# A change to a kernel

A Trainium2 kernel in raw Bass. Each change is traced through the code before it is run; then its result is given, and at the end why.

## The inputs

From the reference program:

~~~python
D_MODEL = 1024
BATCH = 1
SEQ = 256
DEPTH = 1
N_MEM = 256
N_HEADS_A = 8
HEAD_DIM_A = 64
WIDTH_A = N_HEADS_A * HEAD_DIM_A
DILATED_PATTERNS = ((128, 1), (512, 4), (2048, 16))
N_HEADS_B = 8
QK_NOPE_DIM = 64
QK_ROPE_DIM = 32
V_DIM_B = 64
WIDTH_B = N_HEADS_B * V_DIM_B
Q_LORA_RANK = 256
KV_LORA_RANK = 128
ROPE_THETA = 10000.0
MIX_WIDTH = WIDTH_A + WIDTH_B
IN_PROJ_WIDTH = 3 * WIDTH_A + Q_LORA_RANK + KV_LORA_RANK + QK_ROPE_DIM
NUM_BUCKETS = 32
MAX_DISTANCE = 1024
N_HEADS_MEM = 4
HEAD_DIM_MEM = D_MODEL // N_HEADS_MEM
N_EXPERTS = 32
TOP_K = 4
D_EXPERT = D_MODEL
SWIGLU_LIMIT = 7.0
SWIGLU_ALPHA = 1.702
EXPERT_BLOCK = 256
Q_BLOCK = 128
EPS = 1e-6
NEG_INF = -1e30
kernel_name = "hybrid_dilated_mla_moe_encoder"
_drawn_inputs = setup_inputs
def setup_inputs(seed: int = 0) -> dict:
    key = jax.random.key(seed)
    ks = jax.random.split(key, 32)
    f32 = jnp.float32
    L = DEPTH
    def nrm(k, shape, scale):
        return jax.random.normal(k, shape, f32) * scale
    def gain(k, shape):
        return 1.0 + 0.05 * jax.random.normal(k, shape, f32)
    x = nrm(ks[0], (BATCH, SEQ, D_MODEL), 1.0)
    mem = nrm(ks[1], (BATCH, N_MEM, D_MODEL), 1.0)
    positions = (jnp.arange(SEQ, dtype=jnp.int32)[None, :]
                 + jax.random.randint(ks[2], (BATCH, 1), 0, 1024, dtype=jnp.int32))
    return {
        "x": x,
        "mem": mem,
        "positions": positions,
        "g_mix": gain(ks[3], (L, D_MODEL)),
        "w_in": nrm(ks[4], (L, D_MODEL, IN_PROJ_WIDTH), D_MODEL ** -0.5),
        "g_q_a": gain(ks[5], (L, Q_LORA_RANK)),
        "w_q_b": nrm(ks[6], (L, Q_LORA_RANK, N_HEADS_B * (QK_NOPE_DIM + QK_ROPE_DIM)), Q_LORA_RANK ** -0.5),
        "g_kv_a": gain(ks[7], (L, KV_LORA_RANK)),
        "w_kv_b": nrm(ks[8], (L, KV_LORA_RANK, N_HEADS_B * (QK_NOPE_DIM + V_DIM_B)), KV_LORA_RANK ** -0.5),
        "rel_bias": nrm(ks[9], (NUM_BUCKETS, N_HEADS_A), 0.5),
        "g_out_a": gain(ks[10], (L, WIDTH_A)),
        "g_out_b": gain(ks[11], (L, WIDTH_B)),
        "w_o": nrm(ks[12], (L, MIX_WIDTH, D_MODEL), MIX_WIDTH ** -0.5),
        "g_xattn": gain(ks[13], (L, D_MODEL)),
        "g_mem": gain(ks[14], (L, D_MODEL)),
        "w_mq": nrm(ks[15], (L, D_MODEL, D_MODEL), D_MODEL ** -0.5),
        "w_mkv": nrm(ks[16], (L, D_MODEL, 2 * D_MODEL), D_MODEL ** -0.5),
        "w_mo": nrm(ks[17], (L, D_MODEL, D_MODEL), D_MODEL ** -0.5),
        "g_moe": gain(ks[18], (L, D_MODEL)),
        "w_router": nrm(ks[19], (L, D_MODEL, N_EXPERTS), D_MODEL ** -0.5),
        "b_router": nrm(ks[20], (L, N_EXPERTS), 0.01),
        "w_gate_up": nrm(ks[21], (L, N_EXPERTS, D_MODEL, 2 * D_EXPERT), D_MODEL ** -0.5),
        "b_gate_up": nrm(ks[22], (L, N_EXPERTS, 2 * D_EXPERT), 0.02),
        "w_down": nrm(ks[23], (L, N_EXPERTS, D_EXPERT, D_MODEL), D_EXPERT ** -0.5),
        "b_down": nrm(ks[24], (L, N_EXPERTS, D_MODEL), 0.02),
        "g_final": gain(ks[25], (D_MODEL,)),
    }
def setup_inputs(seed=0):
    import zlib
    import numpy as np
    out = dict(_drawn_inputs(seed))
    spreads = {}
    factors = {'g_xattn': 3.959, 'g_mem': 2.746, 'b_gate_up': 6.829, 'b_down': 7.861, 'b_router': 3.597}
    for name, (base, spread) in spreads.items():
        noise = np.random.default_rng([zlib.crc32(name.encode()), seed]).standard_normal(out[name].shape)
        drawn = base * np.exp(spread * noise) if base else spread * noise
        out[name] = __import__('jax').numpy.asarray(drawn.astype(out[name].dtype))
    for name, factor in factors.items():
        out[name] = (out[name] * factor).astype(out[name].dtype)
    return out
~~~

## The kernel

This version passes the check below. Parts that the changes do not touch are left out, as marked.

~~~python
import concourse.bass as bass
from concourse import mybir
from contextlib import ExitStack
import numpy as np
P = 128
D = 1024
SEQ = 256
TT = SEQ // P
KC = D // P
HEADS, DH = 8, 64
WA = HEADS * DH
QL, KVL = 256, 128
ROPE, NOPE = 32, 64
DQB = NOPE + ROPE
ZW = 3 * WA + QL + KVL + ROPE
ZN = ZW // 4
MH, MDH = 4, 256
NB = 32
NE, TOPK = 32, 4
BLK = 64
NOVF = SEQ * TOPK // BLK
NITEM = NE + NOVF
ROWS = 2
SLOT = ROWS * 2048
NGU, NDN = KC // ROWS, KC // (2 * ROWS)
NCH = NGU + NDN
NSLOT = 12
LEAD = 2
PAIRED = range(7, 27)
QUARTERED = (NSLOT, NSLOT + NGU, NSLOT + NCH)
LAST_UP, LAST_DOWN = (NE - 1) * NCH + NGU - 1, NE * NCH - 1
EPS = 1e-6
NORMS = ("x", "mem", "z", "o", "h", "h2", "f")
MEANS = {"x": 1, "mem": 2, "z": 3, "o": 4, "h": 5, "h2": 6, "f": 8}
SCALES = {"x": 1, "z": 2, "h": 3, "h2": 4, "f": 6}
BIG = 4096.0
LIMIT, ALPHA = 7.0, 1.702
PATTERNS = ((128, 1), (512, 4), (2048, 16))
LARGE = (8, 15, 27, 50, 91, 166, 305, 559)
FROM = list(range(8)) + list(LARGE)
ORDER = list(range(15, 0, -1)) + [0] + list(range(17, 32))
STEPS = [-1e9] + [1 - FROM[b + 1] for b in range(14, 0, -1)] + [0] + [FROM[b - 16] for b in range(17, 32)]
C_ID = 0
C_UP = C_ID + P
C_IOTA = C_UP + P
C_EXP = C_IOTA + SEQ
C_STEP = C_EXP + NE
C_FREQ = C_STEP + 1
C_MOD = C_FREQ + ROPE // 2
C_ITEM = C_MOD + NE
C_END = C_ITEM + NITEM
G_MIX, G_X, G_MEM, G_MOE, G_OUT, G_QA, G_KVA = 0, 8, 16, 24, 32, 40, 42
G_END = 43
FRONT = 64
EXTRA = 512
# ... lines 56 to 71 left out
def encoder_kernel(nc, x, xT, mem, pos, pos_col, posk, consts, log_counts, w_in, w_q_b, w_kv_b, rel_cur, rel_prev, w_o,
# ... lines 73 to 76 left out
    ALU = mybir.AluOpType
    ACT = mybir.ActivationFunctionType
    X = mybir.AxisListType.X
    ctx = ExitStack()
    with ctx:
        def sb(name, cols, dt=f32):
            return ctx.enter_context(nc.sbuf_tensor(name, [P, cols], dt))
        ring = sb("ring", NSLOT * SLOT)
        h = sb("h", TT * D)[:, :].rearrange("p (t d) -> p t d", t=TT)
        work = sb("work", FRONT + 2048 + 2048 + EXTRA)
# ... lines 87 to 92 left out
        trig = sb("trig", 6 * 32)
        def region(r, lo, n):
            return ring[:, r * SLOT + lo:r * SLOT + lo + n]
        def col_area(lo, n):
            return work[:, FRONT + 0 + lo:FRONT + 0 + lo + n]
        def pair_area(lo, n):
            return region(11, lo, n)
        def turn_area(lo, n):
            return work[:, FRONT + 2048 + lo:FRONT + 2048 + lo + n]
        def extra_area(lo, n):
            return work[:, FRONT + 4096 + lo:FRONT + 4096 + lo + n]
        def prob_area(lo, n):
            return region(7, lo, n)
        def spl(ap, t):
            return ap.rearrange("p (t d) -> p t d", t=t)
        def slot(j):
            return region(j % NSLOT, 0, SLOT)
        def slot_pair(j):
            return region(j % NSLOT, 0, 2 * SLOT)
        def pair_first(j):
            return j // NCH in PAIRED and j % 2 == 0 and j % NSLOT < NSLOT - 1
        def pieces(j):
            return 4 if j in QUARTERED else 0 if pair_second(j) else 1
        def pair_second(j):
            return j % 2 == 1 and pair_first(j - 1)
        def loads_before(j):
            return sum(pieces(i) for i in range(j % NSLOT, j, NSLOT))
        def up_rows(j, k):
            return slot(j + k // ROWS)[:, k % ROWS * 2 * D:(k % ROWS + 1) * 2 * D]
        def down_rows(j, f):
            return slot(j + NGU + f // (2 * ROWS))[:, f % (2 * ROWS) * D:(f % (2 * ROWS) + 1) * D]
        def over(ap, shape):
            return ap.to_broadcast(shape)
        ident = cst[:, C_ID:C_ID + P]
        def win(k, lo=0, n=ZW):
            return region((8, 9, 0, 1)[k // 2], k % 2 * ZW + lo, n)
        z = spl(region(8, 0, TT * ZW), TT)
        bias = region(9, 0, TT * HEADS * SEQ).rearrange("p (t h k) -> p t h k", t=TT, h=HEADS)
        qb = spl(region(0, 0, TT * HEADS * DQB), TT)
        k96 = spl(region(0, 1536, TT * HEADS * DQB), TT)
        v_b = spl(region(0, 3072, TT * WA), TT)
        wmo = spl(ring[:, 8 * SLOT:8 * SLOT + KC * D], KC)
        def wmkv(k):
            return region((2, 3, 4, 5)[k // 2], k % 2 * 2 * D, 2 * D)
        wo = spl(ring[:, 2 * SLOT:2 * SLOT + KC * D], KC)
        wmq = spl(ring[:, 4 * SLOT:4 * SLOT + KC * D], KC)
        kT_flat = region(10, 0, KC * SEQ)
        kT_mem = spl(kT_flat, KC)
# ... lines 141 to 152 left out
        xgT = gate_s = col_area(0, 512)
        hT = sig_s = col_area(512, 512)
        o_s = col_area(1024, 512)
        xg_s = col_area(1536, 512)
# ... lines 157 to 163 left out
        bdn = turn_area(0, D)[96:96 + NE, :]
        g_row = region(NE * NCH % NSLOT, 0, D)
        spare = turn_area(0, TT * D)
        qT_a = spl(turn_area(0, 4 * SEQ), 4)
# ... lines 168 to 175 left out
        NL = 4
        NPAIR, NSET = HEADS, 3
# ... lines 178 to 188 left out
        quad = ctx.enter_context(nc.psum_tensor("quad", [P, 2048], f32))
        bank = [quad[:, 512 * i:512 * (i + 1)] for i in range(4)]
        y_banks = ctx.enter_context(nc.psum_tensor("y_banks", [P, 2048], f32))
        bank += [y_banks[:, 512 * i:512 * (i + 1)] for i in range(4)]
        score_banks = quad[:, :].rearrange("p (j g t k) -> p j g t k", j=2, g=2, t=TT)
        names = """
# ... lines 195 to 204 left out
            xg_copied xgT_mm mask_ready rank_mm gate_in gate_e gates_ready gtT_mm gtT_ready counts_ready
            chunks_used parts_used gathered xg_ready scattered hid_mm hid_ready out_copied gsel_mm gsel_ready
            pick_ready bsel_ready gtok_ready gate_ready sig_ready up_ready gu_ready hmid_ready bgu_ready
            y_done f_sq f_scaled fin_pool fin_ready
        """.split()
        S = {n: ctx.enter_context(nc.semaphore(n)) for n in names}
        ld_eighth = [ctx.enter_context(nc.semaphore(f"ld_eighth{k}")) for k in range(KC)]
        ld_mkv = [ctx.enter_context(nc.semaphore(f"ld_mkv{k}")) for k in range(KC)]
        ld_tail = {LAST_UP: ld_eighth[0:4], LAST_DOWN: ld_eighth[4:8]}
        ld_slot = [ctx.enter_context(nc.semaphore(f"ld_slot{i}")) for i in range(NSLOT)]
        def rt2(lo, n):
            return rt[:, lo:lo + TT * n].rearrange("p (t n) -> p t n", t=TT)
        lg = rt2(0, NE)
        small = turn_area(1988, 47)
# ... lines 219 to 232 left out
        first_i, last0_i, items_i = (kept[:, 288 + i:289 + i].bitcast(i32) for i in range(3))
        def st(lo, n):
            return stat[:, lo:lo + n]
        stats_of = {n: (st(16 * i, 4), st(16 * i + 4, 4), st(16 * i + 8, 4), st(16 * i + 12, 4))
                    for i, n in enumerate(NORMS)}
        nwt = st(112, 4)
        NU = 2 * HEADS * TT
# ... lines 240 to 248 left out
        WO_BANKS = (0, 1, 2, 3, 6, 4, 5, 7)
        def sums_through(c):
            return c + 1 - (c // 4 + 1)
        block = ctx.enter_context(nc.Block())
        @block.sync
        def _(sp):
# ... lines 255 to 271 left out
            for k in range(KC):
                sp.dma_start(wmkv(k), w_mkv[k * P:(k + 1) * P, :]).then_inc(ld_mkv[k], 16)
                if k == 1:
                    sp.dma_start(wqb, w_q_b.rearrange("(c p) n -> p c n", p=P)).then_inc(S["ld_lora"], 16)
                    sp.dma_start(wkvb, w_kv_b).then_inc(S["ld_lora"], 16)
            wgu = w_gate_up.rearrange("e c p n -> c p e n")
            wdn = w_down.rearrange("e c p n -> c p e n")
            def load_chunk(j):
                e, c = divmod(j, NCH)
                src = wgu[c // 2, :, e, :] if c < NGU else wdn[0, :, e, :]
                sp.dma_start(slot(j), src[:, c % 2 * SLOT:(c % 2 + 1) * SLOT]).then_inc(ld_slot[j % NSLOT], 16)
            def load_quarter(j, q, landed):
                e, c = divmod(j, NCH)
                src = wgu[c // 2, :, e, :] if c < NGU else wdn[0, :, e, :]
                lo = c % 2 * SLOT + q * D
                sp.dma_start(slot(j)[:, q * D:(q + 1) * D], src[:, lo:lo + D]).then_inc(landed, 16)
            sp.wait_ge(S["bias_mm"], 32)
            load_chunk(1)
# ... lines 290 to 303 left out
            sp.dma_start(bdn, b_down).then_inc(S["ld_late"], 16)
            load_chunk(4)
            load_chunk(5)
            sp.wait_ge(S["sm_mm"], MH * TT)
            sp.wait_ge(S["bgu_ready"], 1)
            load_chunk(6)
            sp.wait_ge(S["om_mm"], MH)
            load_chunk(7)
            load_chunk(10)
            sp.wait_ge(S["wm_mm"], 4)
            load_chunk(8)
            sp.wait_ge(S["wm_mm"], 5)
            load_chunk(9)
            sp.wait_ge(S["rt_mm"], 2)
            sp.wait_ge(S["h2_sq"], 4)
            load_chunk(11)
            def last_of(e):
                return sp.value_load(last_i[0:1, e:e + 1], min_val=0, max_val=NITEM - 1)
            def refill_in_quarters(j, lasts):
                e, c = divmod(j - NSLOT, NCH)
                for q in range(4):
                    if q < 3:
                        sp.wait_ge(S["parts_used"], lasts[e] * 6 + (3 * (c // NGU) + q + 1))
                    else:
                        slot_free(j, lasts)
                    load_quarter(j, q, ld_slot[j % NSLOT])
            def slot_free(j, lasts):
                e, c = divmod(j - NSLOT, NCH)
                sp.wait_ge(S["chunks_used"], lasts[e] * NCH + (c + 1))
            sp.wait_ge(S["counts_ready"], 1)
            lasts = {0: sp.value_load(last0_i[0:1, :], min_val=0, max_val=NITEM - 1)}
            for e in range(LEAD, NE):
                if e == LEAD + 1:
                    sp.wait_ge(S["ends_ready"], 1)
                if e > LEAD:
                    lasts = {e - LEAD: last_of(e - LEAD)}
                for j in range(e * NCH, (e + 1) * NCH):
                    if pair_first(j):
                        slot_free(j + 1, lasts)
                        src = wgu[j % NCH // 2, :, e, :] if j % NCH < NGU else wdn[0, :, e, :]
                        sp.dma_start(slot_pair(j), src).then_inc(ld_slot[j % NSLOT], 16)
                    elif j in QUARTERED:
                        refill_in_quarters(j, lasts)
                    elif j in ld_tail:
                        slot_free(j, lasts)
                        for q in range(4):
                            load_quarter(j, q, ld_tail[j][q])
                    elif not pair_second(j):
                        slot_free(j, lasts)
                        load_chunk(j)
            slot_free(NE * NCH, {NE - LEAD: last_of(NE - LEAD)})
            sp.dma_start(g_row, g_final.rearrange("(a n) -> a n", a=1).to_broadcast([P, D])).then_inc(S["ld_wr"], 16)
            for i, (t, n) in enumerate(((1, 0), (0, 1), (1, 1), (0, 0))):
                if (t, n) == (0, 1):
                    sp.wait_ge(S["fin_pool"], 1)
                else:
                    sp.wait_ge(S["fin_ready"], (1, None, 2, 3)[i])
                sp.dma_start(out[t * P:(t + 1) * P, n * 512:(n + 1) * 512], h[:, t, n * 512:(n + 1) * 512]).then_inc(S["st_out"], 16)
            sp.wait_ge(S["st_out"], 16 * 4)
        @block.scalar
        def _(act):
# ... lines 365 to 371 left out
            def root(of, n):
                ms, y0 = stats_of[of][1][:, 0:n], stats_of[of][2][:, 0:n]
                act.wait_ge(S["ms_ready"], MEANS[of])
                act.activation(y0, ms, ACT.Sqrt).then_inc(S["root_ready"], 1)
            def fetch_table(i, func):
                act.activation(stat[:, 212 + i:213 + i], stats_of["x"][3][:, 0:1], func)
# ... lines 378 to 390 left out
            for i in range(0, 8, 2):
                act.wait_ge(S["z_mm"], i + 1)
                act.activation(z[:, i // 4, (i % 4) * ZN:(i % 4 + 1) * ZN], bank[i][:, 0:ZN], ACT.Copy,
                               scale=stats_of["x"][3][:, i // 4:i // 4 + 1]).then_inc(S["z_act"], 1)
            act.wait_ge(S["z_act"], 4)
# ... lines 396 to 402 left out
            def mem_keys(j, b):
                act.wait_ge(S["kT_mm"], j + 1)
                act.activation(kT_mem[:, 2 * j:2 * j + 2, :], spl(bank[b][:, :], 2), ACT.Copy).then_inc(S["kT_ready"], 1)
            def mem_values_out(j, b):
                act.wait_ge(S["v_mm"], j + 1)
                t, n = divmod(j, 2)
                act.activation(v_mem[:, t, n * 512:(n + 1) * 512], bank[b][:, :], ACT.Copy).then_inc(S["v_ready"], 1)
            mem_keys(0, 6)
            mem_keys(1, 7)
            act.wait_ge(S["rs_ready"], SCALES["z"])
            for j in range(4):
                act.wait_ge(S["qb_mm"], j + 1)
                t, n = divmod(j, 2)
                act.activation(qb[:, t, n * 384:(n + 1) * 384], bank[j][:, 0:384], ACT.Copy,
                               scale=stats_of["z"][3][:, t:t + 1]).then_inc(S["qb_ready"], 1)
            for j in range(2):
                act.wait_ge(S["aT_mm"], j + 1)
                act.activation(qT_a[:, 2 * j:2 * j + 2, :], spl(bank[j][:, :], 2), ACT.Copy,
                               scale=-DH ** -0.5).then_inc(S["qTa_ready"], 1)
            mem_keys(2, 4)
# ... lines 423 to 425 left out
            for j in range(4):
                act.wait_ge(S["q96_mm"], j + 1)
                act.activation(qT96[0:DQB, 2 * j:2 * j + 2, :], spl(bank[j][0:DQB, :], 2), ACT.Copy,
                               scale=DQB ** -0.5).then_inc(S["q96_ready"], 1)
            for j in range(4):
                act.wait_ge(S["k96_mm"], j + 1)
                act.activation(kT96[0:DQB, 2 * j:2 * j + 2, :], spl(bank[4 + j][0:DQB, :], 2), ACT.Copy).then_inc(S["k96_ready"], 1)
            def exponentials(c):
                act.wait_ge(S["s_read"], c + 1)
                if c >= 4:
                    act.wait_ge(S["pT_mm"], c - 2)
                for g in range(2):
                    for t in range(TT):
                        u = 4 * c + 2 * g + t
                        src = score[c % NSET][:, g, t, :] if c < 4 else score_banks[:, c % 2, g, t, :]
                        ins = act.activation(score[c % NSET][:, g, t, :], src, ACT.Exp, bias=nmax[:, u:u + 1],
                                             scale=-1.0 if c < 4 else 1.0, accum_out=den[:, u:u + 1])
                ins.then_inc(S["e_ready"], 1)
            def transposed(c):
                act.wait_ge(S["pT_mm"], c + 1)
                if c >= 2:
                    act.wait_ge(S["pv_mm"], c - 1)
                act.activation(probT[:, c % 2, 0, :, :], spl(bank[4][:, :], 2), ACT.Copy).then_inc(S["pT_act"], 1)
            def pair_out(c):
                act.wait_ge(S["pv_mm"], c + 1)
                o = bank[6][:, 0:SEQ]
                act.activation(oT[:, c, :], o, ACT.Copy, scale=gain[:, G_OUT + c:G_OUT + c + 1]).then_inc(S["oT_ready"], 1)
                dst = square_s[:, c % 2, :] if c % 4 else square_sum[:, c // 4, :]
                if c >= 2 and (c - 2) % 4:
                    act.wait_ge(S["oss_pool"], sums_through(c - 2))
                act.activation(dst, o, ACT.Square).then_inc(S["osq_ready"], 1)
# ... lines 457 to 473 left out
            for j in range(4):
                act.wait_ge(S["qm_mm"], j + 1)
                act.activation(qT_m[:, 2 * j:2 * j + 2, :], spl(bank[4 + j][:, :], 2), ACT.Copy,
                               scale=MDH ** -0.5).then_inc(S["qm_ready"], 1)
            def mem_transposed(v):
                act.wait_ge(S["pmT_mm"], v + 1)
                if v >= 2:
                    act.wait_ge(S["om_mm"], v - 1)
                act.activation(probT_m[:, v % 2, :, :], spl(bank[2 + v % 2][:, :], 2), ACT.Copy).then_inc(S["pmT_ready"], 1)
            def mem_out(v):
                act.wait_ge(S["om_mm"], v + 1)
                act.activation(oT_m[:, 2 * v:2 * v + 2, :], spl(bank[4 + v % 2][:, :], 2), ACT.Copy).then_inc(S["om_ready"], 1)
            act.wait_ge(S["rs_ready"], SCALES["h"])
            for u in range(MH * TT):
# ... lines 488 to 490 left out
                act.activation(prob_m[:, u % NL, :], bank[(0, 1, 6, 7)[u % 4]][:, 0:SEQ], ACT.Exp, bias=nm8[:, u:u + 1],
                               scale=stats_of["h"][3][:, u % TT:u % TT + 1],
                               accum_out=dn8[:, u:u + 1]).then_inc(S["em_ready"], 1)
                if u % TT == 1 and u >= 3:
                    mem_transposed(u // TT - 1)
                if u == 7:
# ... lines 497 to 501 left out
            def half_squared(t, n):
                act.wait_ge(S["h2_ready"], 2 * t + n + 1)
                act.activation(square_late[n], h[:, t, n * 512:(n + 1) * 512], ACT.Square, scale=D ** -0.5,
                               accum_out=stats_of["h2"][0][:, 2 * t + n:2 * t + n + 1]).then_inc(S["h2_sq"], 1)
            def token_root(t):
                act.wait_ge(S["ms_ready"], MEANS["h2"] + t)
                act.activation(stats_of["h2"][2][:, t:t + 1], stats_of["h2"][1][:, t:t + 1], ACT.Sqrt).then_inc(S["root_ready"], 1)
# ... lines 509 to 511 left out
                token_root(t)
            def gathered_copy(w):
                act.wait_ge(S["gathered"], w + 1)
                act.activation(xg_s, bank[2][:, :], ACT.Copy).then_inc(S["xg_copied"], 1)
            act.wait_ge(S["gate_in"], 1)
            for t in range(TT):
                act.activation(eg[:, t, :], top[:, t, 0:TOPK], ACT.Exp, bias=nmax0[:, t:t + 1],
                               accum_out=esum[:, t:t + 1])
                act.activation(ex[:, t, :], lg[:, t, :], ACT.Exp, bias=nmax0[:, t:t + 1]).then_inc(S["gate_e"], 1)
            gathered_copy(0)
            act.wait_ge(S["gtT_mm"], 1)
            act.activation(gT, bank[2][0:NE, 0:SEQ], ACT.Copy).then_inc(S["gtT_ready"], 1)
            act.wait_ge(S["counts_ready"], 1)
            items = act.value_load(items_i[0:1, :], min_val=NE, max_val=NITEM - 1)
            with act.Fori(0, items) as w:
                act.wait_ge(S["gate_ready"], w + 1)
                act.activation(sig_s, gate_s, ACT.Sigmoid, scale=ALPHA).then_inc(S["sig_ready"], 1)
                gathered_copy(w + 1)
                act.wait_ge(S["hid_mm"], w + 1)
                act.activation(hT, bank[2][:, :], ACT.Copy).then_inc(S["hid_ready"], 1)
                act.wait_ge(S["chunks_used"], w * NCH + NCH)
                act.wait_ge(S["scattered"], w + 1)
                act.activation(o_s, bank[3][:, :], ACT.Copy).then_inc(S["out_copied"], 1)
                act.wait_ge(S["gsel_mm"], w + 1)
                act.activation(gsel, bank[2][:, 0:TT * P], ACT.Copy).then_inc(S["gsel_ready"], 1)
            fetch_table(4, ACT.Sqrt)
            ss, ms, y0, rs = stats_of["f"]
            act.wait_ge(S["y_done"], 1)
            act.activation(spare[:, 0:512], bank[4][:, :], ACT.Square, scale=D ** -0.5,
                           accum_out=ss[:, 0:1]).then_inc(S["f_sq"], 1)
            act.wait_ge(S["y_done"], 2)
            act.activation(col_area(0, D), y_banks[:, D:2 * D], ACT.Square, scale=D ** -0.5,
                           accum_out=ss[:, 2:3]).then_inc(S["f_sq"], 1)
            root("f", 2)
            act.wait_ge(S["rs_ready"], SCALES["f"])
            act.activation(h[:, 0, 512:D], bank[5][:, :], ACT.Copy, scale=rs[:, 0:1]).then_inc(S["f_scaled"], 1)
        @block.gpsimd
        def _(pool):
# ... lines 550 to 563 left out
        def _(dve):
            links = [0]
            def link(ins):
                links[0] += 1
                ins.then_inc(S["vec_chain"], 1)
                dve.wait_ge(S["vec_chain"], links[0])
            def mean_square(of, n, width):
                ss, ms = stats_of[of][0][:, 0:n], stats_of[of][1][:, 0:n]
                dve.tensor_scalar(ms, ss, 1.0 / width, EPS, ALU.mult, ALU.add).then_inc(S["ms_ready"], 1)
            def refine(of, n):
                ms, y0, rs = (a[:, 0:n] for a in stats_of[of][1:4])
                nw = nwt[:, 0:n]
                dve.wait_ge(S["root_ready"], MEANS[of])
                link(dve.reciprocal(y0, y0))
                link(dve.tensor_tensor(nw, ms, y0, ALU.mult))
                link(dve.tensor_tensor(nw, nw, y0, ALU.mult))
                link(dve.tensor_scalar(nw, nw, -0.5, 1.5, ALU.mult, ALU.add))
                link(dve.tensor_tensor(rs, nw, y0, ALU.mult))
                return rs
            def with_gain(dst, src, col, n, m):
                return dve.tensor_tensor(dst, src, over(gain[:, col:col + n].unsqueeze(2), [P, n, m]), ALU.mult)
            def gained(dst, mm, ready, col, banks, tiles=range(TT)):
                for i in [2 * t + b for t in tiles for b in range(2)]:
                    t, b = divmod(i, 2)
                    dve.wait_ge(mm, i + 1)
                    with_gain(dst[:, 4 * b:4 * b + 4, t * P:(t + 1) * P], spl(bank[banks[i]][:, :], 4),
                              col + 4 * b, 4, P).then_inc(ready, 1)
# ... lines 591 to 605 left out
            def bucket_steps(half_no):
                n = SEQ // 8
                keys = posk_f[:, half_no * n:(half_no + 1) * n]
                dve.scalar_tensor_tensor(steps[half_no], over(keys.unsqueeze(2), [P, n, SEQ]), cst[:, C_STEP:C_STEP + 1],
                                         over(posrow[:, :].unsqueeze(1), [P, n, SEQ]), ALU.subtract,
                                         ALU.is_ge).then_inc(S["steps_ready"], 1)
# ... lines 612 to 663 left out
            for j in range(4):
                t, n = divmod(j, 2)
                dve.wait_ge(S["kvb_mm"], j + 1)
                src = bank[4 + j][:, :].rearrange("p (h n) -> p h n", h=4)
                kd = k96[:, t, :].rearrange("p (h n) -> p h n", h=HEADS)
                vd = v_b[:, t, :].rearrange("p (h n) -> p h n", h=HEADS)
                r = rs[:, 2 + t:3 + t]
                dve.tensor_scalar(kd[:, 4 * n:4 * n + 4, 0:NOPE], src[:, :, 0:NOPE], r, None, ALU.mult)
                dve.tensor_scalar(vd[:, 4 * n:4 * n + 4, :], src[:, :, NOPE:NOPE + DH], r, None, ALU.mult).then_inc(S["kvb_ready"], 1)
            for j in range(2):
                dve.wait_ge(S["aT_mm"], 3 + j)
# ... lines 675 to 701 left out
            def bias_out(f):
                hf, t, c = f // 16, f // 8 % 2, f % 8
                dve.wait_ge(S["bias_mm"], f + 1)
                k0 = hf * P + c * 16
                dve.tensor_reduce(bias[:, t, :, k0:k0 + 16].rearrange("p h k -> p k h"),
                                  bank[f % 4][:, 0:384].rearrange("p (k h s) -> p k h s", k=16, s=3), X,
                                  ALU.add).then_inc(S["bias_ev"], 1)
            def add_counts(hf, t):
                dve.wait_ge(S["bias_ev"], 16 * hf + 8 * t + 8)
                part_of = bias[:, t, :, hf * P:(hf + 1) * P]
                lo = t * SEQ + hf * P
                dve.tensor_tensor(part_of, part_of, over(log_m[:, lo:lo + P].unsqueeze(1), [P, HEADS, P]),
                                  ALU.subtract).then_inc(S["counts_in"], 1)
# ... lines 715 to 725 left out
            def score_minima(c):
                dve.wait_ge(S["s_mm"], c + 1)
                if c >= NSET:
                    dve.wait_ge(S["pT_mm"], c - 2)
                for g in range(2):
                    for t in range(TT):
                        u = 4 * c + 2 * g + t
                        ins = dve.tensor_tensor_reduce(score[c % NSET][:, g, t, :], score_banks[:, c % 2, g, t, :],
                                                       bias[:, t, 2 * c + g, :], 1.0, 3.0e38, ALU.add, ALU.min,
                                                       nmax[:, u:u + 1])
                ins.then_inc(S["s_read"], 1)
            def score_maxima(c):
                dve.wait_ge(S["s_mm"], c + 1)
                dve.tensor_reduce(nmax[:, 4 * c:4 * c + 4], score_banks[:, c % 2, :, :, :].rearrange("p g t k -> p (g t) k"),
                                  X, ALU.max, negate=True).then_inc(S["s_read"], 1)
            def normalise(c):
                dve.wait_ge(S["e_ready"], c + 1)
                r4 = rden[:, 4 * c:4 * c + 4]
                link(dve.reciprocal(r4, den[:, 4 * c:4 * c + 4]))
                e4 = score[c % NSET].rearrange("p g t k -> p (g t) k")
                dve.tensor_tensor(e4, e4, over(r4.unsqueeze(2), [P, 4, SEQ]), ALU.mult).then_inc(S["p_ready"], 1)
            def transposed(c):
                dve.wait_ge(S["pT_mm"], c + 1)
                if c >= 2:
                    dve.wait_ge(S["pv_mm"], c - 1)
                dve.tensor_copy(probT[:, c % 2, 1, :, :], spl(bank[5][:, :], 2)).then_inc(S["pT_vec"], 1)
# ... lines 752 to 765 left out
            def mixed_gained(t, b):
                dve.wait_ge(S["hT_mm"], 2 * t + b + 1)
                with_gain(hT_s[:, 4 * b:4 * b + 4, t * P:(t + 1) * P], spl(bank[2 * t + b][:, :], 4),
                          G_X + 4 * b, 4, P).then_inc(S["hTs_ready"], 1)
# ... lines 770 to 787 left out
            def mem_normalise(u):
                dve.wait_ge(S["em_ready"], u + 1)
                link(dve.reciprocal(rd8[:, u:u + 1], dn8[:, u:u + 1]))
                dve.tensor_scalar(prob_m[:, u % NL, :], prob_m[:, u % NL, :], rd8[:, u:u + 1], None,
                                  ALU.mult).then_inc(S["pm_ready"], 1)
# ... lines 793 to 807 left out
            def residual(j):
                t, n = divmod(j, 2)
                dve.wait_ge(S["wm_mm"], j + 1 if j < 3 else 5)
                hs = h[:, t, n * 512:(n + 1) * 512]
                dve.tensor_tensor(hs, bank[(0, 1, 6, 7)[j]][:, :], hs, ALU.add).then_inc(S["h2_ready"], 1)
            def columns(t, b):
                dve.wait_ge(S["h3T_mm"], 2 * t + b + 1)
                with_gain(h3T[t][:, 4 * b:4 * b + 4, :], spl(bank[2 + 2 * t + b][:, :], 4),
                          G_MOE + 4 * b, 4, P).then_inc(S["h3T_ready"], 1)
            def token_rs(t):
                ss, ms, y0, rs = stats_of["h2"]
                nw = nwt[:, t:t + 1]
                dve.wait_ge(S["h2_sq"], 2 * t + 2)
                dve.scalar_tensor_tensor(ms[:, t:t + 1], ss[:, 2 * t:2 * t + 1], EPS, ss[:, 2 * t + 1:2 * t + 2], ALU.add,
                                         ALU.add).then_inc(S["ms_ready"], 1)
                dve.wait_ge(S["root_ready"], MEANS["h2"] + t)
                link(dve.reciprocal(y0[:, t:t + 1], y0[:, t:t + 1]))
                link(dve.scalar_tensor_tensor(nw, ms[:, t:t + 1], y0[:, t:t + 1], y0[:, t:t + 1], ALU.mult, ALU.mult))
                link(dve.tensor_scalar(nw, nw, -0.5, 1.5, ALU.mult, ALU.add))
                dve.tensor_tensor(rs[:, t:t + 1], nw, y0[:, t:t + 1], ALU.mult).then_inc(S["rs_ready"], 1)
                dve.wait_ge(S["rs_ready"], SCALES["h2"] + t)
            def top_experts(t):
                dve.wait_ge(S["rt_mm"], t + 1)
                link(dve.scalar_tensor_tensor(lg[:, t, :], bank[t][:, 0:NE], stats_of["h2"][3][:, t:t + 1], brow, ALU.mult,
                                              ALU.add))
                link(dve.max(top[:, t, :], lg[:, t, :]))
                link(dve.max_index(topi[:, t, :], top[:, t, :], lg[:, t, :]))
                link(dve.tensor_tensor(oh[t], over(cst[:, C_EXP:C_EXP + NE].unsqueeze(1), [P, TOPK, NE]),
                                       over(topi[:, t, 0:TOPK].unsqueeze(2), [P, TOPK, NE]), ALU.is_equal))
                dve.tensor_reduce(mask_bf[:, t, :], oh[t].rearrange("p j e -> p e j"), X, ALU.max).then_inc(S["mask_ready"], 1)
                dve.wait_ge(S["mask_ready"], t + 1)
                link(dve.tensor_scalar(unset[:, t, :], mask_bf[:, t, :], BIG, -BIG, ALU.mult, ALU.add))
            def choose(e, off):
                for t in range(TT):
                    dve.tensor_scalar(pick[:, t, :], cst[:, bass.ds(off + C_IOTA, BLK)], place_e[:, t, bass.ds(e, 1)],
                                      stats_of["h2"][3][:, t:t + 1], ALU.is_equal, ALU.mult).then_inc(S["pick_ready"], 1)
            def choose_bias(e):
                dve.tensor_copy(bsel[0:96, :], over(cst[0:96, bass.ds(e + C_MOD, 1)], [96, BLK])).then_inc(S["bsel_ready"], 1)
            def gathered_out(w, parts=1):
                dve.wait_ge(S["xgT_mm"], w + 1)
                halves = gain[:, G_MOE:G_MOE + KC].rearrange("p (n c) -> p c n", n=2)
                m = 4 // parts
                for i in range(0, 4, m):
                    dve.tensor_tensor(xgT.rearrange("p (c n s) -> p c n s", c=4, n=2)[:, i:i + m, :, :],
                                      bank[3][:, :].rearrange("p (c n s) -> p c n s", c=4, n=2)[:, i:i + m, :, :],
                                      over(halves[:, i:i + m, :].unsqueeze(3), [P, m, 2, BLK]), ALU.mult).then_inc(S["xg_ready"], 1)
# ... lines 854 to 905 left out
            with dve.Fori(0, items) as w:
# ... lines 907 to 912 left out
                choose(e_nxt, off_nxt)
                dve.wait_ge(S["chunks_used"], w * NCH + 1)
                choose_bias(e_nxt)
                dve.wait_ge(S["chunks_used"], w * NCH + NGU)
                dve.tensor_scalar(gate_s, bank[0][:, :], LIMIT, None, ALU.min).then_inc(S["gate_ready"], 1)
                dve.tensor_scalar(up_s, bank[1][:, :], LIMIT, -LIMIT, ALU.min, ALU.max).then_inc(S["up_ready"], 1)
# ... lines 919 to 931 left out
            def out_scaled(t, n):
                dve.scalar_tensor_tensor(h[:, t, n * 512:(n + 1) * 512], bank[4 + 2 * t + n][:, :], rs[:, t:t + 1],
                                         g_row[:, n * 512:(n + 1) * 512], ALU.mult, ALU.mult).then_inc(S["fin_ready"], 1)
# ... lines 935 to 949 left out
        def _(pe):
            mm = pe.matmul
            def transposes(src, ready, per, done, banks, tiles=range(TT)):
                for t in tiles:
                    if ready:
                        pe.wait_ge(ready, per * (t + 1))
                    for b in range(2):
                        for j in range(4):
                            c = 4 * b + j
                            ins = pe.transpose(bank[banks[2 * t + b]][:, j * P:(j + 1) * P],
                                               src[:, t, c * P:(c + 1) * P], ident)
                        ins.then_inc(done, 1)
# ... lines 962 to 986 left out
            def mem_keys(c, b):
                for k in range(KC):
                    if c == 0:
                        pe.wait_ge(ld_mkv[k], 16)
                    ins = mm(bank[b][:, c % 2 * SEQ:(c % 2 + 1) * SEQ], wmkv(k)[:, c * P:(c + 1) * P], nT[:, k, :],
                             start=(k == 0), stop=(k == KC - 1))
                if c % 2:
                    ins.then_inc(S["kT_mm"], 1)
            def mem_values_in(t, banks):
                for n in range(2):
                    for k in range(KC):
                        ins = mm(bank[banks[n]][:, :], nT[:, k, t * P:(t + 1) * P], wmkv(k)[:, D + n * 512:D + (n + 1) * 512],
                                 start=(k == 0), stop=(k == KC - 1))
                    ins.then_inc(S["v_mm"], 1)
# ... lines 1001 to 1024 left out
            def bias_fill(f):
                hf, t, c = f // 16, f // 8 % 2, f % 8
                if f >= 4:
                    pe.wait_ge(S["bias_ev"], f - 3)
                for k in range(4):
                    ins = mm(bank[f % 4][:, 96 * k:96 * (k + 1)], steps[hf][:, 4 * c + k, t * P:(t + 1) * P], delta4[:, :],
                             start=True, stop=True)
                ins.then_inc(S["bias_mm"], 1)
# ... lines 1033 to 1087 left out
            def probs_transposed(c):
                pe.wait_ge(S["p_ready"], c + 1)
                if c >= 1:
                    pe.wait_ge(S["pT_act"], c)
                    pe.wait_ge(S["pT_vec"], c)
                for g in range(2):
                    for t in range(TT):
                        for m in range(TT):
                            ins = pe.transpose(bank[4 + g][:, m * SEQ + t * P:m * SEQ + (t + 1) * P],
                                               score[c % NSET][:, g, t, m * P:(m + 1) * P], ident)
                ins.then_inc(S["pT_mm"], 1)
# ... lines 1099 to 1111 left out
            def late_values(n, ks):
                if ks[0] == 0:
                    pe.wait_ge(S["v_ready"], n + 2)
                for k in ks:
                    ins = mm(bank[7][:, :], nT[:, k, P:2 * P], wmkv(k)[:, D + n * 512:D + (n + 1) * 512],
                             start=(k == 0), stop=(k == KC - 1))
                if ks[-1] == KC - 1:
                    ins.then_inc(S["v_mm"], 1)
            def mixed_out(j, ks=range(4)):
                t, g, n = j // 4, j // 2 % 2, j % 2
                for k in ks:
                    ins = mm(bank[WO_BANKS[j]][:, :], oT[:, 4 * g + k, t * P:(t + 1) * P],
                             wo[:, 4 * g + k, n * 512:(n + 1) * 512], start=(k == 0), stop=(k == 3))
                if ks[-1] == 3:
                    ins.then_inc(S["wo_mm"], 1)
            def mixed_columns(t, b):
                pe.wait_ge(S["h_ready"], 4 * t + 3 + b)
                for j in range(4):
                    c = 4 * b + j
                    ins = pe.transpose(bank[2 * t + b][:, j * P:(j + 1) * P], h[:, t, c * P:(c + 1) * P], ident)
                ins.then_inc(S["hT_mm"], 1)
            def mem_queries(c, ks):
                for k in ks:
                    ins = mm(bank[4 + c // 2][:, c % 2 * SEQ:(c % 2 + 1) * SEQ], wmq[:, k, c * P:(c + 1) * P], hT_s[:, k, :],
                             start=(k == 0), stop=(k == KC - 1))
                if c % 2 and ks[-1] == KC - 1:
                    ins.then_inc(S["qm_mm"], 1)
# ... lines 1139 to 1158 left out
            for j in range(2, 8):
# ... lines 1160 to 1167 left out
                if j == 7:
# ... lines 1169 to 1171 left out
                    mixed_out(j, range(2, 4))
                else:
                    mixed_out(j)
                if j == 5:
# ... lines 1176 to 1188 left out
            def mem_scores(u):
                hd, t = divmod(u, TT)
                if u < MH:
                    pe.wait_ge(S["qm_ready"], u + 1 if u >= 2 else hd + 1)
                if u in (2, 3):
                    pe.wait_ge(S["qm_ready"], 4)
# ... lines 1195 to 1201 left out
            def mem_probs(hd):
                pe.wait_ge(S["pm_ready"], 2 * hd + 2)
                if hd >= 2:
                    pe.wait_ge(S["pmT_ready"], hd - 1)
                for t in range(TT):
                    for m in range(TT):
                        ins = pe.transpose(bank[2 + hd % 2][:, m * SEQ + t * P:m * SEQ + (t + 1) * P],
                                           prob_m[:, (2 * hd + t) % NL, m * P:(m + 1) * P], ident)
                ins.then_inc(S["pmT_mm"], 1)
            def mem_values(hd):
                pe.wait_ge(S["pmT_ready"], hd + 1)
                if hd >= 2:
                    pe.wait_ge(S["om_ready"], hd - 1)
                for j in range(2):
                    for m in range(TT):
                        c = 2 * hd + j
                        ins = mm(bank[4 + hd % 2][:, j * SEQ:(j + 1) * SEQ], v_mem[:, m, c * P:(c + 1) * P],
                                 probT_m[:, hd % 2, m, :], start=(m == 0), stop=(m == TT - 1))
                ins.then_inc(S["om_mm"], 1)
# ... lines 1221 to 1232 left out
            def memory_out(j, ks):
                t, n = divmod(j, 2)
                for k in ks:
                    ins = mm(bank[(0, 1, 6, 7)[j]][:, :], oT_m[:, k, t * P:(t + 1) * P],
                             wmo[:, k, n * 512:(n + 1) * 512], start=(k == 0), stop=(k == KC - 1))
                return ins
            def columns(t, b):
                pe.wait_ge(S["h2_ready"], 2 * t + b + 1)
                for c in range(4 * b, 4 * b + 4):
                    ins = pe.transpose(bank[2 + 2 * t + b][:, c % 4 * P:(c % 4 + 1) * P], h[:, t, c * P:(c + 1) * P], ident)
                ins.then_inc(S["h3T_mm"], 1)
            def router(t, b):
                pe.wait_ge(S["h3T_ready"], 2 * t + b + 1)
                for k in range(4 * b, 4 * b + 4):
                    ins = mm(bank[t][:, 0:NE], h3T[t][:, k, :], wr[:, k, :], start=(k == 0), stop=(k == KC - 1))
                return ins
            def residual_in(t, n):
                pe.wait_ge(S["h2_ready"], 2 * t + n + 1)
                mm(bank[4 + 2 * t + n][:, :], ident, h[:, t, n * 512:(n + 1) * 512], start=True, stop=False,
                   skip_group_check=True)
# ... lines 1253 to 1276 left out
            def gather(first=False):
                for t in range(TT):
                    if first:
                        pe.wait_ge(S["pick_ready"], t + 1)
                    for n in range(2):
                        ins = mm(bank[2][n * BLK:(n + 1) * BLK, :], pick[:, t, :], h[:, t, n * 512:(n + 1) * 512],
                                 start=(t == 0), stop=(t == TT - 1))
                ins.then_inc(S["gathered"], 1)
            def gathered_columns(w):
                pe.wait_ge(S["xg_copied"], w + 1)
                for c in range(4):
                    ins = pe.transpose(bank[3][:, c * P:(c + 1) * P], xg_s[:, c * P:(c + 1) * P], ident)
                ins.then_inc(S["xgT_mm"], 1)
            def scatter(tiles=range(TT), last=False):
                for t in tiles:
                    for n in range(2):
                        lo = n * BLK
                        ins = mm(bank[4 + 2 * t + n][:, :], gsel[lo:lo + BLK, t * P:(t + 1) * P], o_s[lo:lo + BLK, :],
                                 start=False, stop=last, skip_group_check=True)
                return ins
            def biases(w):
                pe.wait_ge(S["bsel_ready"], w + 1)
                for n in range(4):
                    lo = n % 2 * BLK
                    mm(bank[n // 2][lo:lo + BLK, :], bsel[0:96, :], bgu[0:96, n * 512:(n + 1) * 512], start=True, stop=False)
            def chunk_in(j):
                if pair_second(j):
                    j -= 1
                if j not in ld_tail:
                    pe.wait_ge(ld_slot[j % NSLOT], 16 * (loads_before(j) + pieces(j)))
            def quarter_in(j, q):
                if j in ld_tail:
                    pe.wait_ge(ld_tail[j][q], 32)
            def item(w, j):
                pe.wait_ge(S["xg_ready"], w + 1)
                for k in range(KC):
                    if k == 2:
                        pe.wait_ge(S["xg_ready"], w + 2)
                    if k % ROWS == 0:
                        chunk_in(j + k // ROWS)
                    for n in range(4):
                        if n % 2 == 0:
                            quarter_in(j + k // ROWS, k % ROWS * 2 + n // 2)
                        lo = n % 2 * BLK
                        ins = mm(bank[n // 2][lo:lo + BLK, :], xgT[:, k % 4 * P + k // 4 * BLK:k % 4 * P + k // 4 * BLK + BLK],
                                 up_rows(j, k)[:, n * 512:(n + 1) * 512], start=False, stop=(k == KC - 1))
                        if j < LEAD * NCH and n % 2 and 2 * k + n // 2 < 3:
                            ins.then_inc(S["parts_used"], 1)
                    if k % ROWS == ROWS - 1:
                        ins.then_inc(S["chunks_used"], 1)
                pe.wait_ge(S["gsel_ready"], w + 1)
                pe.wait_ge(S["pick_ready"], w * TT + 2 * TT)
                gather()
                pe.wait_ge(S["out_copied"], w + 1)
                scatter().then_inc(S["scattered"], 1)
                gathered_columns(w + 1)
                pe.wait_ge(S["hmid_ready"], w + 1)
                for c in range(4):
                    ins = pe.transpose(bank[2][:, c * P:(c + 1) * P], h_s[:, c * P:(c + 1) * P], ident)
                ins.then_inc(S["hid_mm"], 1)
                biases(w + 1)
                pe.wait_ge(S["xg_ready"], w + 3)
                pe.wait_ge(S["hid_ready"], w + 1)
                for f in range(KC):
                    if f % (2 * ROWS) == 0:
                        chunk_in(j + NGU + f // (2 * ROWS))
                    quarter_in(j + NGU + f // (2 * ROWS), f % (2 * ROWS))
                    lhs = hT[:, f % 4 * P + f // 4 * BLK:f % 4 * P + f // 4 * BLK + BLK]
                    for n in range(2):
                        ins = mm(bank[3][n * BLK:(n + 1) * BLK, :], lhs,
                                 down_rows(j, f)[:, n * 512:(n + 1) * 512], start=(f == 0), stop=(f == KC - 1))
                    if j < LEAD * NCH and f < 2 * ROWS - 1:
                        ins.then_inc(S["parts_used"], 1)
                    if f % (2 * ROWS) == 2 * ROWS - 1:
                        ins.then_inc(S["chunks_used"], 1)
                pe.wait_ge(S["gtok_ready"], w + 1)
                for t in range(TT):
                    ins = pe.transpose(bank[2][:, t * P:(t + 1) * P], gtok[:, t, :, :].rearrange("p n s -> p (n s)"), ident)
                ins.then_inc(S["gsel_mm"], 1)
            def end_of(e):
                return pe.value_load(end_i[0:1, e:e + 1], min_val=1, max_val=NITEM - 1)
            residual_in(1, 1)
            gather(first=True)
            pe.wait_ge(S["counts_ready"], 1)
            first = pe.value_load(first_i[0:1, :], min_val=1, max_val=NITEM - 1)
            gathered_columns(0)
            pe.wait_ge(S["gates_ready"], 2)
            for t in range(TT):
                ins = pe.transpose(bank[2][0:NE, t * P:(t + 1) * P], gates_e[:, t, :], ident)
            ins.then_inc(S["gtT_mm"], 1)
            biases(0)
# ... lines 1368 to 1370 left out
            def down_biases():
                pe.wait_ge(S["gtT_ready"], 1)
                pe.wait_ge(S["ld_late"], 64)
                for t in range(TT):
                    for n in range(2):
                        ins = mm(bank[4 + 2 * t + n][:, :], gT[:, t * P:(t + 1) * P], bdn[:, n * 512:(n + 1) * 512],
                                 start=False, stop=False, skip_group_check=True)
            pe.wait_ge(S["ends_ready"], 1)
            for e in range(1, NE):
                if e == NE // 2:
                    down_biases()
                with pe.Fori(end_of(e - 1), end_of(e)) as w:
                    item(w, e * NCH)
            items = end_of(NE - 1)
            pe.wait_ge(S["out_copied"], items + 1)
# ... lines 1386 to 1388 left out
def kernel(x, mem, positions, g_mix, w_in, g_q_a, w_q_b, g_kv_a, w_kv_b, rel_bias, g_out_a, g_out_b, w_o,
# ... lines 1390 to 1393 left out
    def cols(g):
        return np.asarray(g).reshape(-1, P).T
    def by_partition(w, chunks):
        w = np.asarray(w)
        return w.reshape(NE, chunks, -1, P, w.shape[-1]).transpose(0, 1, 3, 2, 4).reshape(NE, chunks, P, -1)
    def by_column(a):
        return a.T.reshape(KC, P, SEQ).transpose(1, 0, 2).reshape(P, KC * SEQ)
# ... lines 1401 to 1407 left out
    ins = {
# ... lines 1409 to 1412 left out
        "rel_cur": np.tile(rel_cur, (P // NB, 1)), "rel_prev": np.tile(rel_prev, (P // NB, 1)),
        "w_o": w_o[0], "w_mq": w_mq[0], "w_mkv": w_mkv[0], "w_mo": w_mo[0],
        "w_router": w_router[0], "b_router": b_router[0], "w_gate_up": by_partition(w_gate_up[0], NGU // 2),
        "b_gate_up": b_gate_up[0], "w_down": by_partition(w_down[0], NDN // 2), "b_down": b_down[0], "g_final": g_final,
    }
    nc = bacc.Bacc("TRN2", target_bir_lowering=False, num_devices=1, dynamic_dma_scratch_size=1024)
    arrays, args = {}, []
    for name, a in ins.items():
        a = np.ascontiguousarray(a)
        arrays[f"in_{name}"] = a
        args.append(nc.dram_tensor(f"in_{name}", a.shape, mybir.dt.from_np(a.dtype), kind="ExternalInput").ap())
    args.append(nc.dram_tensor("out", (SEQ, D), mybir.dt.float32, kind="ExternalOutput").ap())
# ... lines 1425 to 1428 left out
~~~

## The check

Each version is built for the chip and then run in the instruction-level simulator with its race detector on. The run must end, and the outputs must be finite and agree with the reference within bounds. A version can fail by a data race, a semaphore race, a deadlock, NaN or inf, wrong values, a read of memory that it has not written, or a refusal by the build. The simulator fills memory that was never written with NaN and refuses most reads of bytes that still belong to an earlier tile.

## Change 1, to the kernel above

~~~diff
--- before.py
+++ after.py
@@ -27,7 +27,7 @@
 NSLOT = 12
 LEAD = 2
 PAIRED = range(7, 27)
-QUARTERED = (NSLOT, NSLOT + NGU, NSLOT + NCH)
+HALVED = (NSLOT, NSLOT + 1, NSLOT + 2)
 LAST_UP, LAST_DOWN = (NE - 1) * NCH + NGU - 1, NE * NCH - 1
 EPS = 1e-6
 NORMS = ("x", "mem", "z", "o", "h", "h2", "f")
@@ -112,7 +112,7 @@
         def pair_first(j):
             return j // NCH in PAIRED and j % 2 == 0 and j % NSLOT < NSLOT - 1
         def pieces(j):
-            return 4 if j in QUARTERED else 0 if pair_second(j) else 1
+            return 2 if j in HALVED else 0 if pair_second(j) else 1
         def pair_second(j):
             return j % 2 == 1 and pair_first(j - 1)
         def loads_before(j):
@@ -319,14 +319,16 @@
             load_chunk(11)
             def last_of(e):
                 return sp.value_load(last_i[0:1, e:e + 1], min_val=0, max_val=NITEM - 1)
-            def refill_in_quarters(j, lasts):
+            def refill_in_halves(j, lasts):
                 e, c = divmod(j - NSLOT, NCH)
-                for q in range(4):
-                    if q < 3:
-                        sp.wait_ge(S["parts_used"], lasts[e] * 6 + (3 * (c // NGU) + q + 1))
+                src = wgu[c // 2, :, e + LEAD, :]
+                for q in range(2):
+                    if q == 0:
+                        sp.wait_ge(S["parts_used"], lasts[e] * 3 + (c + 1))
                     else:
                         slot_free(j, lasts)
-                    load_quarter(j, q, ld_slot[j % NSLOT])
+                    lo = c % 2 * SLOT + q * 2 * D
+                    sp.dma_start(slot(j)[:, q * 2 * D:(q + 1) * 2 * D], src[:, lo:lo + 2 * D]).then_inc(ld_slot[j % NSLOT], 16)
             def slot_free(j, lasts):
                 e, c = divmod(j - NSLOT, NCH)
                 sp.wait_ge(S["chunks_used"], lasts[e] * NCH + (c + 1))
@@ -342,8 +344,8 @@
                         slot_free(j + 1, lasts)
                         src = wgu[j % NCH // 2, :, e, :] if j % NCH < NGU else wdn[0, :, e, :]
                         sp.dma_start(slot_pair(j), src).then_inc(ld_slot[j % NSLOT], 16)
-                    elif j in QUARTERED:
-                        refill_in_quarters(j, lasts)
+                    elif j in HALVED:
+                        refill_in_halves(j, lasts)
                     elif j in ld_tail:
                         slot_free(j, lasts)
                         for q in range(4):
@@ -528,7 +530,8 @@
                 act.activation(sig_s, gate_s, ACT.Sigmoid, scale=ALPHA).then_inc(S["sig_ready"], 1)
                 gathered_copy(w + 1)
                 act.wait_ge(S["hid_mm"], w + 1)
-                act.activation(hT, bank[2][:, :], ACT.Copy).then_inc(S["hid_ready"], 1)
+                for i in range(2):
+                    act.activation(hT[:, 256 * i:256 * (i + 1)], bank[2][:, 256 * i:256 * (i + 1)], ACT.Copy).then_inc(S["hid_ready"], 1)
                 act.wait_ge(S["chunks_used"], w * NCH + NCH)
                 act.wait_ge(S["scattered"], w + 1)
                 act.activation(o_s, bank[3][:, :], ACT.Copy).then_inc(S["out_copied"], 1)
@@ -1320,7 +1323,7 @@
                         lo = n % 2 * BLK
                         ins = mm(bank[n // 2][lo:lo + BLK, :], xgT[:, k % 4 * P + k // 4 * BLK:k % 4 * P + k // 4 * BLK + BLK],
                                  up_rows(j, k)[:, n * 512:(n + 1) * 512], start=False, stop=(k == KC - 1))
-                        if j < LEAD * NCH and n % 2 and 2 * k + n // 2 < 3:
+                        if j == 0 and k in (0, 2, 4) and n == 3:
                             ins.then_inc(S["parts_used"], 1)
                     if k % ROWS == ROWS - 1:
                         ins.then_inc(S["chunks_used"], 1)
@@ -1336,8 +1339,9 @@
                 ins.then_inc(S["hid_mm"], 1)
                 biases(w + 1)
                 pe.wait_ge(S["xg_ready"], w + 3)
-                pe.wait_ge(S["hid_ready"], w + 1)
                 for f in range(KC):
+                    if f in (0, 2):
+                        pe.wait_ge(S["hid_ready"], w * 2 + (f // 2 + 1))
                     if f % (2 * ROWS) == 0:
                         chunk_in(j + NGU + f // (2 * ROWS))
                     quarter_in(j + NGU + f // (2 * ROWS), f % (2 * ROWS))
@@ -1345,8 +1349,6 @@
                     for n in range(2):
                         ins = mm(bank[3][n * BLK:(n + 1) * BLK, :], lhs,
                                  down_rows(j, f)[:, n * 512:(n + 1) * 512], start=(f == 0), stop=(f == KC - 1))
-                    if j < LEAD * NCH and f < 2 * ROWS - 1:
-                        ins.then_inc(S["parts_used"], 1)
                     if f % (2 * ROWS) == 2 * ROWS - 1:
                         ins.then_inc(S["chunks_used"], 1)
                 pe.wait_ge(S["gtok_ready"], w + 1)
~~~

### Trace

1. The hunks in order.
   - `QUARTERED` (12, 16, 18) becomes `HALVED` (12, 13, 14).
   - `pieces` returns 2 for those chunks. It feeds the wait values on `ld_slot`.
   - The sync refill sends two DMAs of 2*D columns, gated by `parts_used` with 3 per item and then by `slot_free`.
   - The dispatch branch is renamed.
   - ACT's copy of bank 2 into `hT` is split in two, with two increments of `hid_ready`.
   - PE raises `parts_used` only for j == 0, at k = 0, 2, 4 with n == 3.
   - PE waits on `hid_ready` at f = 0 and f = 2.
   - The `parts_used` increments of the down stage are removed.

2. Constants: ROWS = 2, SLOT = 4096, NGU = 4, NDN = 2, NCH = 6, NSLOT = 12. Chunks 12, 13 and 14 are expert 2's chunks 0, 1 and 2, all gate-up, in slots 0, 1 and 2. Each replaces expert 0's chunk of the same number.

3. Does the source of each half match? `divmod(j - NSLOT, NCH)` gives e = 0 and c = 0, 1, 2. `wgu[c // 2, :, e + LEAD, :]` is expert 2, block 0, 0, 1, shape [128, 8192]. `lo = c % 2 * SLOT + q * 2 * D` gives 0 and 2048 for c = 0, 4096 and 6144 for c = 1, and 0 and 2048 for c = 2. The destination is `slot(j)[:, q*2048:(q+1)*2048]`. Both sides are [128, 2048], and the two halves tile the 4096 columns exactly as `load_chunk` would. The data are right.

4. Is the first half free when `parts_used` permits it? `up_rows(0, 0)` is slot 0 columns 0:2048, and its last reader is the n = 3 matmul of k = 0. `up_rows(0, 2)` is the first half of slot 1, and `up_rows(0, 4)` that of slot 2. The increments sit on exactly those n = 3 matmuls. The Trainium skill's TensorE page says matmuls start and complete in program order, so n = 0, 1 and 2 are finished too. The second halves belong to k = 1, 3, 5, whose last matmul raises `chunks_used`. `slot_free` waits for that.

5. Do the counts agree over several items of expert 0? Every item with j = 0 adds 3, so item 0 ends at 3 and item 1 at 6. With `lasts[0]` = L the waits are 3L+1, 3L+2 and 3L+3, met by k = 0, 2 and 4 of item L. For L = 0 they are 1, 2, 3; for L = 1 they are 4, 5, 6. The value cannot be reached in an earlier item, whose maximum is 3L. The computation of `last0_i` is in lines left out, but the old formula multiplied the same `lasts[0]` by 6 and used the same item numbering. The k = 0, 2, 4 matmuls are not the `k % ROWS == ROWS - 1` ones, so no instruction takes two increments.

6. Who waited on the removed increments? The old down-stage parts served chunk 16, and expert 1's served chunk 18. Both now take `slot_free(j, lasts)` and `load_chunk(j)`. Chunk 16 has e = 0, c = 4, and waits for `chunks_used` ≥ 6L+5. Chunk 18 has e = 1, c = 0, with `lasts = {1: last_of(1)}` set at e = 3. Both keys exist. No printed line still waits on the old numbers. `load_quarter` stays for `ld_tail`.

7. Do PE's `ld_slot` waits match? Slot 0 at j = 0 waits 16. At j = 12 it waits 16*(1+2) = 48, after one full load and two halves. At j = 24 it waits 64. Slot 1 and slot 2 follow the same sums. Slot 4 at j = 16 is now 32, and slot 6 at j = 18 is 32; both are single loads. Later pairs use `pieces` 1 and 0 through the same functions; j = 42 is slot 6 with waits built from the sum. The two halves may be in flight together on one semaphore, and the DMA page warns that partial counts then mean nothing. The only later wait is for the full 48, and chunk 24 is not issued until expert 2 has used slot 0, which follows that wait. The earlier wait of 16 precedes the matmuls that license the refill. No mixed count can satisfy a wait.

8. Could the sync queue now stall PE? The waits for 12, 13, 14, 15, 16, 17 rise monotonically through item L, and PE needs only slots 0–5 as already loaded there, then slots 6–11 for expert 1. These were issued before the refill loop. Refilling 16 and 18 later delays only data for experts 2 and 3. There is no cycle.

9. The split of `hT`. Which columns does each f read? f%4*128 + f//4*64 gives f = 0: 0–63, f = 1: 128–191, f = 2: 256–319, f = 3: 384–447, f = 4: 64–127, f = 5: 192–255, f = 6: 320–383, f = 7: 448–511. The first copy covers 0–255 and serves f = 0, 1, 4, 5. The second covers 256–511 and serves f = 2, 3, 6, 7. PE waits 2w+1 before f = 0 and 2w+2 before f = 2. For w = 0 these are 1 and 2; for w = 5 they are 11 and 12. Before item w the count is exactly 2w at most, because the next copy needs the next `hid_mm`. ACT is strict FIFO, so the order of the two increments is the order of the copies.

10. Does the second copy collide with the early down matmuls? It reads bank 2 while f = 0, 1 write bank 3. Different banks do not collide by the PSUM page. It writes `hT` columns 256–511 while PE reads 0–63 and 128–191. PE's next write of bank 2 is the `gtok` transpose after f = 7, past the 2w+2 wait. The next write of `hT` is `sig_s`, behind `gate_ready` w+1 of the next item, which needs that item's gate-up matmuls and therefore the end of this item's down matmuls.

11. Bank 3 at f = 0: `pe.wait_ge(S["xg_ready"], w + 3)` remains in front of the loop, so VectorE has read the gathered columns. `out_copied` for the previous contents was waited on earlier in the item.

12. Does another engine wait on `hid_ready` with one per item? No printed line does. The vector loop is partly left out (907–912, 919–931), and so is most of the gpsimd block. The verdict does not rest on those. Operand rules: the copies are fp32 from PSUM to SBUF on ScalarE, [128, 256], which is legal. No space is added.

13. Weighing: nothing found fails. The riskiest new access is the first-half refill of slots 0–2 while PE still reads the second half; it is closed by the `parts_used` increment on the n = 3 matmul of k = 0, 2, 4. Next is the early start of the down matmuls, closed by the 2w+2 wait at f = 2. The forecast is that the version passes, with the residual risk in unseen waits.

Verdict before the run: it passes the check (chance of passing: 93 in 100).

### Result

The version passed the check. It also gave the right result on a Trainium2 chip.

## Why change 1 passed

A near version failed with a data race:

~~~text
PsumBankConflict: PSUM bank conflict (core 0): Activation READ(quad) and the earlier PE WRITE(quad) both use PSUM bank 2, partitions 0-31, and nothing orders them: the earlier instruction is PE instruction #809 and engine Activation is only synchronized with PE instructions through #807.
Prior Instruction I-3142 :  PE Matmult out=[dt.float32@quad_set+1408:[[2048, 128], [1, 128]]] in=[dt.float32@cst_set:[[641, 128], [1, 128]], dt.float32@work_set+4544:[[4672, 128], [1, 128]]] start_tensor_calc=True stop_tensor_calc=True is_transpose=True tile_size=(128, 128) tile_position=(0, 0)  update:S[hid_mm]++1
[cut]
~~~

From that version to this one:

~~~diff
--- before.py
+++ after.py
@@ -530,6 +530,6 @@
                 act.activation(sig_s, gate_s, ACT.Sigmoid, scale=ALPHA).then_inc(S["sig_ready"], 1)
                 gathered_copy(w + 1)
+                act.wait_ge(S["hid_mm"], w + 1)
                 for i in range(2):
-                    act.wait_ge(S["hid_mm"], w * 2 + (i + 1))
                     act.activation(hT[:, 256 * i:256 * (i + 1)], bank[2][:, 256 * i:256 * (i + 1)], ACT.Copy).then_inc(S["hid_ready"], 1)
                 act.wait_ge(S["chunks_used"], w * NCH + NCH)
@@ -1337,6 +1337,5 @@
                 for c in range(4):
                     ins = pe.transpose(bank[2][:, c * P:(c + 1) * P], h_s[:, c * P:(c + 1) * P], ident)
-                    if c % 2:
-                        ins.then_inc(S["hid_mm"], 1)
+                ins.then_inc(S["hid_mm"], 1)
                 biases(w + 1)
                 pe.wait_ge(S["xg_ready"], w + 3)
~~~

The easiest place to break is the split copy of `bank[2]` into `hT`. PE fills that bank with four transposes, 128 columns each, and ACT reads it in halves of 256. The halves are disjoint columns but one bank, and the Trainium skill's PSUM page has engines collide by bank and 32-partition quadrant, not by address.

This version keeps `act.wait_ge(S["hid_mm"], w + 1)` in front of the two copies. PE raises `hid_mm` once, after c = 3. Matmuls complete in program order by the TensorE page, so all four transposes are finished before either copy reads. Only the release to PE is split: `hid_ready` reaches 2w+1 and then 2w+2, awaited at f = 0 and f = 2. While the second copy still reads bank 2, f = 0 and 1 write bank 3.

The near version raised `hid_mm` after c = 1 and c = 3, and its first copy waited only for 2w+1. The message shows ACT synchronised through PE #807 while #809 writes `quad_set+1408`. That is 1024 + 384, so c = 3 in bank 2, and the write carries `hid_mm`. The first copy is the likely reader, since the message gives ACT only as `READ(quad)`.

The trace in hindsight. The forecast was right. Steps 9 and 10 decided it: columns 0–255 serve f = 0, 1, 4, 5, columns 256–511 the rest, and down matmuls write bank 3. The recounted waits hold: 48 and 64 on slot 0, 3L+1 to 3L+3 on `parts_used`, 6L+5 for chunk 16.

One gap remains. No step tested the first copy against PE's own transposes into bank 2, the spot where the near version failed; step 9 mentions `hid_mm` only in passing. Step 5 rested on the left-out computation of `last0_i`, and step 12 could rule out another wait on `hid_ready` only in the printed lines, with vector and gpsimd lines unseen. The passing run settles those doubts for the run inputs.

To carry over. When an evacuation of one PSUM bank is split into column halves, check that the reader still waits for every PE write into that bank and the same quadrants that nothing else orders with the read: the signal to the consumer of the SBUF copy may come per half, but disjoint columns of a bank still collide.
